# A change to a kernel

A Trainium2 kernel in raw Bass. Each change is traced through the code before it is run; then its result is given, and at the end why.

## The inputs

From the reference program:

~~~python
D_MODEL = 1024
BATCH = 1
SEQ = 256
DEPTH = 2
N_MIXERS = 2
HEAD_DIM = 64
N_HEADS = D_MODEL // HEAD_DIM
N_KV = 4
GQA = N_HEADS // N_KV
ROT_DIM = HEAD_DIM // 4
ROPE_THETA = 500000.0
NORM_EPS = 1e-6
Q_W = N_HEADS * HEAD_DIM
KV_W = N_KV * HEAD_DIM
CMP_LEN = 32
CMP_STRIDE = 16
CMP_HID = 4 * HEAD_DIM
SEL_BLOCK = 64
SEL_COUNT = 8
WINDOW = 256
NSA_Q_BLOCK = 32
NSA_IN = 2 * Q_W + 6 * KV_W + 3 * N_HEADS
MOBA_BLOCK = 256
MOBA_TOPK = 3
MOBA_Q_BLOCK = 8
MOBA_IN = 2 * Q_W + 2 * KV_W
N_A = (DEPTH + 1) // 2
N_B = DEPTH // 2
DEPTH_2 = 1
FFN_HIDDEN = 2816
FFN_RESIDUAL_WEIGHT = 0.5
MLA_HEADS = 8
MLA_NOPE_DIM = 64
MLA_ROPE_DIM = 32
MLA_V_DIM = 64
Q_LORA_RANK = 192
KV_LORA_RANK = 128
ROPE_THETA_2 = 10000.0
MAX_POS_OFFSET = 1024
FOX_HEADS = 8
FOX_HEAD_DIM = 64
FOX_WIDTH = FOX_HEADS * FOX_HEAD_DIM
FOX_BF_MIN = 1.0
FOX_BF_MAX = 6.0
MLA_WIDTH = MLA_HEADS * MLA_V_DIM
Q_BLOCK = 128
RMS_EPS = 1e-6
IN_WIDTH = sum(IN_SPLIT_SIZES)
_drawn_inputs = setup_inputs
def setup_inputs(seed=0):
    out = dict(first_inputs(seed))
    for name, value in second_inputs(seed + 1).items():
        if name != "x":
            out[name + "_2"] = value
    return out
def setup_inputs(seed=0):
    import zlib
    import numpy as np
    out = dict(_drawn_inputs(seed))
    spreads = {}
    factors = {'norm_g': 8.0,
     'ada_b': 5.153,
     'nsa_q_norm': 8.0,
     'nsa_k_norm': 8.0,
     'nsa_cmp_pe': 7.2,
     'nsa_cmp_b1': 8.0,
     'nsa_gate_b': 8.0,
     'moba_q_norm': 8.0,
     'moba_k_norm': 8.0,
     'ffn1_norm_2': 6.582,
     'mix_norm_2': 8.0,
     'mla_q_lat_norm_2': 8.0,
     'mla_kv_lat_norm_2': 22.754,
     'mla_q_nope_gain_2': 22.884,
     'mla_q_rope_gain_2': 27.446,
     'mla_k_nope_gain_2': 21.895,
     'mla_k_rope_gain_2': 32.736,
     'fox_q_gain_2': 8.0,
     'fox_k_gain_2': 8.0,
     'b_gate_2': 64.0,
     'ffn2_norm_2': 25.868}
    for name, (base, spread) in spreads.items():
        noise = np.random.default_rng([zlib.crc32(name.encode()), seed]).standard_normal(out[name].shape)
        drawn = base * np.exp(spread * noise) if base else spread * noise
        out[name] = __import__('jax').numpy.asarray(drawn.astype(out[name].dtype))
    for name, factor in factors.items():
        out[name] = (out[name] * factor).astype(out[name].dtype)
    return out
~~~

## The kernel

This version passes the check below. Parts that the changes do not touch are left out, as marked.

~~~python
import numpy as np
import concourse.bass as bass
from concourse import mybir
from concourse.alu_op_type import AluOpType as ALU
from contextlib import ExitStack
F32, F32R, I32 = mybir.dt.float32, mybir.dt.float32r, mybir.dt.int32
ACT = mybir.ActivationFunctionType
AX = mybir.AxisListType
P = 128
D = 1024
S = 256
TT = S // P
KT = D // P
HD = 64
# ... lines 15 to 44 left out
def unit_list():
    ada = lambda i, n0, n1: units_of([(f"ada{i}_{n}", KT, 512, False) for n in range(n0, n1)])
    ffn = lambda i: units_of([(f"ffn{i}_up{n}", KT, 512, True) for n in range(FT // 2)]
                             + [(f"ffn{i}_down{n}", FT, 512, True) for n in range(2)])
    one = lambda name, k=KT, n=512, split=True: units_of([(name, k, n, split)])
    two = lambda name, k=KT: one(f"{name}0", k) + one(f"{name}1", k)
    z, out, out2 = two("moba_z"), two("nsa_out"), two("moba_out")
    a, b = ada(0, 4, 6) + ada(1, 0, 4), ada(1, 4, 6)
# ... lines 53 to 59 stand in the diff
             + [kcvc[0]] + early[0:2] + [kcvc[1]] + early[2:4] + [kskw[0]] + early[4:6] + [kskw[1]] + early[6:8]
             + kcvc[2:] + kskw[2:] + heads
             + one("nsa_vsvw") + nsa
             + two("moba_q") + one("moba_kv") + z[:Z_FIRST] + moba
             + ffn(1)
             + one("mix_lat", KT, LAT) + one("fox_q") + one("fox_k") + one("fox_v")
             + one("mla_qn", 2) + one("mla_qr", 2, 256) + one("mla_kn", 1) + one("mla_v", 1)
             + two("gate_mla") + two("gate_fox") + two("br_fox", KT // 2) + two("br_mla", KT // 2) + two("mix_out")
             + ffn(2))
    units, at = [], 0
# ... lines 70 to 74 left out
    at, out = 0, {}
# ... lines 76 to 117 left out
    def at(self, key=0):
        return self.sem, self.values[key] if self.counted else 0
    def now(self):
        return self.sem, self.n
class Lane:
    def __init__(self, eng):
        self.eng, self.met = eng, {}
    def wait_ge(self, sem, value):
        if self.met.get(sem.name, 0) < value:
            self.eng.wait_ge(sem, value)
            self.met[sem.name] = value
class Rehearsal:
    def then_inc(self, sem, by):
        return self
    def wait_ge(self, sem, value):
        return self
# ... lines 134 to 138 left out
def program(nc, wts, cols_d, rows_d, const_d, pos_d, gate_bias_d, x_d, out_d):
    units, _ = unit_list()
    of, size = {}, {}
    for u, (name, _, _, n, _, kt, _) in enumerate(units):
# ... lines 143 to 147 left out
    with ctx:
# ... lines 149 to 151 left out
        def signal(name, by=1):
            signals.append(Signal(ctx.enter_context(nc.semaphore(name)), by))
            return signals[-1]
# ... lines 155 to 158 left out
        ada = sb("ada", [P, 2, 3 * KT])
        h_hi, h_lo = (sb(n, [P, KT, S], F32R) for n in ("h_hi", "h_lo"))
        scr = sb("scr", [P, TT, D])
# ... lines 162 to 165 left out
        tmp = [sb(f"tmp{i}", [P, 512]) for i in range(2)]
        banks = [ctx.enter_context(nc.psum_tensor(f"bank{i}", [P, 512], F32)) for i in range(8)]
# ... lines 168 to 219 left out
        o_hi, o_lo = (qs[:, :, :].rearrange("p (k i) s -> p i k s", i=2)[:, i, :, :] for i in range(2))
# ... lines 221 to 256 left out
        rounded, rested, streamed = (signal(n) for n in ("w_rounded", "w_rested", "w_streamed"))
        dve_step, act_step, pool_step = (signal(n) for n in ("dve_step", "act_step", "pool_step"))
        masks_done = signal("masks_done")
        filled, zeroed, cond_done, turns_reduced, cos_reduced, sin_done, cos_done, tables_done = (
            signal(n) for n in ("filled", "zeroed", "cond_done", "turns_reduced", "cos_reduced", "sin_done",
                                "cos_done", "tables_done"))
        ada_direct = signal("ada_direct")
        ada_scaled, ada_summed, ada_mac, ada_turned, ada_cols, ada_done, gate_row_done = (
# ... lines 265 to 272 stand in the diff
                                "heads_turned", "heads_placed", "mix_placed"))
        parity_even, parity_odd, tokens_paired, flat_done, cmp_used, gelu_done, cmp_down, kc_squared, kc_normed = (
            signal(n) for n in ("parity_even", "parity_odd", "tokens_paired", "flat_done", "cmp_used", "gelu_done",
                                "cmp_down", "kc_squared", "kc_normed"))
        kc_power, kc_doubled, kc_turned, kc_placed, vc_done, c_scored, c_masked, c_shifted, c_exped = (
            signal(n) for n in ("kc_power", "kc_doubled", "kc_turned", "kc_placed", "vc_done", "c_scored", "c_masked",
                                "c_shifted", "c_exped"))
        c_turned, pc_done, kc_rounded = signal("c_turned"), signal("pc_done"), signal("kc_rounded")
        gate_biased, gate_tanh, gates_turned, gates_done, z_tanh, z_done, v_done = (
            signal(n) for n in ("gate_biased", "gate_tanh", "gates_turned", "gates_done", "z_tanh", "z_done",
                                "v_done"))
        m_scored, m_reduced, shift_done, shift_first = (
            signal(n) for n in ("m_scored", "m_reduced", "shift_done", "shift_first"))
        scored, masked, shifted, exped, divided, p_turned, p_copied, valued = (
            signal(n) for n in ("scored", "masked", "shifted", "exped", "divided", "p_turned", "p_copied", "valued"))
        o_gated, o_rounded, o_rested, o_evicted, o_summed, o_turned, heads_rounded = (
            signal(n) for n in ("o_gated", "o_rounded", "o_rested", "o_evicted", "o_summed", "o_turned",
                                "heads_rounded"))
        y_gated, x_added, silu_done, act_done, a_rounded, a_rested = (
# ... lines 292 to 361 left out
        def head_items(w, scale, v0, kt0):
            return [dict(q=lambda t, h=h: q2_t[0:w, h, t * P:(t + 1) * P], k=lambda n, h=h: k2_t[0:w, h, 0:n],
                         v=lambda j, h=h: tokv2[:, j, v0 + h // 2 * P:v0 + (h // 2 + 1) * P], scale=scale,
                         out=o_acc[:, (h % 2) * S:(h % 2 + 1) * S],
                         close=kt0 + h // 2 if h % 2 else None, st=[stat(TT) for _ in range(4)])
                    for h in range(8)]
        mix_items = head_items(FK, 1.0, 512, 4) + head_items(MQ, MQ ** -0.5, 0, 0)
        parts = ((0, QL), (QL, KVL), (QL + KVL, MR))
        lat_ms, lat_rs = stat(TT * 3), stat(TT * 3)
# ... lines 371 to 377 stand in the diff
            return banks[4 + (kp if i == 0 else kp % 3)]
        def tensor(e):
            w = Lane(e)
            def linear(name, pair, lhs, ready, tokens_out, free, k0=0, late=lambda k: [], between=None):
                hi, lo = lhs
                kts, n = size[name]
                pb, k = pairs[pair], 0
                for j, u in enumerate(of[name]):
                    m, wh, wl = units[u][2], w_hi[place[u] % NSPLIT], w_lo[place[u] % NSPLIT]
                    w.wait_ge(*rounded.at(u))
                    w.wait_ge(*rested.at(u))
                    for kk in range(m):
                        for at in ready(k0 + k + kk):
                            w.wait_ge(*at)
                    if j == 0:
                        for at in free:
                            w.wait_ge(*at)
                    for t in range(TT if tokens_out else 0):
                        for kk, q, p in [(a, 0, b) for a in range(m) for b in range(2)] + [(a, 1, 0) for a in range(m)]:
                            xs = (hi, lo)[q][:, k0 + k + kk, t * P:(t + 1) * P]
                            for at in late(k + kk) if q else ():
                                w.wait_ge(*at)
                            mm = e.matmul(pb[t][:, 0:n], xs, (wh, wl)[p][:, kk * n:(kk + 1) * n],
                                          start=(k + kk == 0 and q == 0 and p == 0),
                                          stop=(k + kk == kts - 1 and q == 1))
                        mm.then_inc(*streamed((u, t)))
                        if between and t == 0:
                            between(j)
                    for kk in range(0 if tokens_out else m):
                        for b in range(n // P):
                            o = pb[b // 2][:, (b % 2) * S:(b % 2) * S + S]
                            xs = [z[:, k0 + k + kk, :] for z in (hi, lo)]
                            ws = [z[:, kk * n + b * P:kk * n + (b + 1) * P] for z in (wh, wl)]
                            for i, (p, q) in enumerate(((0, 0), (0, 1), (1, 0))):
                                mm = e.matmul(o, ws[p], xs[q], start=(k + kk == 0 and i == 0 and b % 2 == 0),
                                              stop=(k + kk == kts - 1 and i == 2 and (b % 2 == 1 or b == n // P - 1)),
                                              skip_group_check=True)
                    if not tokens_out:
                        mm.then_inc(*streamed((u, 1)))
                    k += m
                    yield j
            def whole(steps):
                for _ in steps:
                    pass
            def turn(bank, pieces):
                w.wait_ge(*eye_in.at())
                for o, src in pieces:
                    mm = e.transpose(bank[0:int(np.prod(src.shape[1:])), o:o + src.shape[0]], src, ident)
                return mm
            def ada_columns(c, bank, free):
                acc, n = ada_acc[(c // 2 if c < 4 else c) % 2], c % 6
                w.wait_ge(*eye_in.at())
                w.wait_ge(*(ada_mac.at((c, last_row[c])) if c < 4 else ada_summed.at((c, KT - 1))))
# ... lines 431 to 450 left out
            def norm_turns(i, free, kps=range(KT // 2)):
                for kp in kps:
# ... lines 453 to 456 left out
                    turn(b, [(kk * S + t * P, scr[:, t, (2 * kp + kk) * P:(2 * kp + kk + 1) * P])
                             for kk in range(2) for t in range(TT)]).then_inc(*x_turned((i, kp)))
            def plain_turns(i, kps, stage, free):
                for kp in kps:
# ... lines 461 to 463 left out
                    w.wait_ge(*(free[kp] if kp < 3 else h_rested.at((i, 1))))
                    turn(b, [(kk * S + t * P, x[:, t, (2 * kp + kk) * P:(2 * kp + kk + 1) * P])
                             for kk in range(2) for t in range(TT)]).then_inc(*x_turned((i, kp)))
            def h_of(i):
                return lambda k: [z.at((i, k, 1) if i == 1 else (i, k)) for z in (h_rounded, h_rested)]
            def q_turns(name, p2, bank, free):
                w.wait_ge(*hn_roped.at((name, 1, 0)))
                w.wait_ge(*hn_scaled.at((name, 1, 0)))
                w.wait_ge(*free)
                c0 = int(name[-1]) * 512 + p2 * 2 * P
                turn(bank, [((pp * TT + tt) * P, tokq[:, tt, c0 + pp * P:c0 + (pp + 1) * P])
                            for pp in range(2) for tt in range(TT)]).then_inc(*heads_turned((name, p2)))
            def k_turns(name, br, bank, free):
                w.wait_ge(*hn_roped.at((name, 1, len(hn[name]["parts"]) - 1)))
                w.wait_ge(*hn_scaled.at((name, 1, len(hn[name]["parts"]) - 1)))
                w.wait_ge(*free)
                turn(bank, [((g2 * TT + tt) * P, tokk[:, tt, br * S + g2 * P:br * S + (g2 + 1) * P])
                            for g2 in range(2) for tt in range(TT)]).then_inc(*heads_turned((name, br)))
# ... lines 482 to 519 left out
            def maxima_scores(s, n, free):
# ... lines 521 to 524 left out
                w.wait_ge(*heads_placed.at(("nsa_kskw", 1) if s == "nsa" else ("moba_kv", 0)))
# ... lines 526 to 555 left out
            def pair_attention(s, v_ready, bank_free, hook):
                n, ov = len(slots[s]), values_of(s)
                def values(i, x):
                    it, p = slots[s][i]["items"][x], soft_t[x]
                    w.wait_ge(*exped.at((s, i, x, 1)))
# ... lines 561 to 576 left out
                for i in range(n + 3):
# ... lines 578 to 586 left out
                    if pr is not None:
                        w.wait_ge(*(o_summed.at((s, i - 2)) if s == "nsa" else o_gated.at((s, pr))))
# ... lines 589 to 648 left out
            for i in range(2):
                w.wait_ge(*parity_even.at(1))
                w.wait_ge(*parity_odd.at(1))
                w.wait_ge(*ada_done.at((0, 1)))
                w.wait_ge(*spread.at((0, 1 + i)))
# ... lines 654 to 670 left out
            for k in compress_up(1, banks[2], gelu_done.at((0, 1))):
                if k == 8:
                    w.wait_ge(*kc_doubled.at())
                    w.wait_ge(*kc_normed.at())
                    turn(banks[5], [(0, kc2[:, :, :].rearrange("p a d -> p (a d)"))]).then_inc(*kc_turned())
# ... lines 676 to 694 left out
            for j in linear("nsa_z1", 1, (h_hi, h_lo), h_of(0), False, [m_reduced.at(("nsa", 6))]):
                for n in range(12 + 2 * j, 14 + 2 * j) if j < 3 else ():
                    maxima_scores("nsa", n, filling_free("nsa", n, first))
                if j < 2:
                    compressed_scores(j, (banks[5], banks[6]),
                                      (c_masked.at(0) if j else m_reduced.at(("nsa", 9)),))
                if j == 2:
                    ada_columns(4, banks[0], z_done.at(("nsa_z0", 1)))
                if j == 3:
# ... lines 704 to 710 stand in the diff
                w.wait_ge(*rounded.at(u))
                w.wait_ge(*rested.at(u))
                for at in free:
                    w.wait_ge(*at)
                for kk in range(m):
                    xs = [z[:, k + kk, t * P:(t + 1) * P] for z in (hi, lo)]
                    ws = [z[:, kk * n:(kk + 1) * n] for z in (wh, wl)]
                    for i, (q, p) in enumerate(((0, 0), (0, 1), (1, 0))):
                        if q == 1 or i == 0:
                            w.wait_ge(*ready(k + kk, t)[q])
# ... lines 721 to 726 stand in the diff
                if i == 1:
                    ada_columns(5, banks[0], pc_done.at(1))
                if i in (1, 2, 3):
                    for n in range(16 + 2 * i, 18 + 2 * i):
# ... lines 731 to 779 stand in the diff
                            [hn_scaled.at(("moba_kv", 1, 0)), v_done.at(("moba", 1))]):
                for n in range(max(4 * j - 4, 0), 4 * j):
                    maxima_scores("moba", n, filling_free("moba", n, first))
            outs2 = [linear("moba_out0", 1, (o_hi, o_lo), o_two("moba"), True, [z_done.at(("moba_z1", 1))]),
                     linear("moba_out1", 0, (o_hi, o_lo), o_two("moba"), True,
                            [o_rested.at(("moba", 3)), o_evicted.at(("moba", 3))])]
            def moba_hook(i):
# ... lines 787 to 829 left out
            for j in linear("fox_q", 1, (h_hi, h_lo), h_of(3), True, [x_added.at(("ffn1", 1, 1))]):
                if j == 3:
                    w.wait_ge(*const_in.at())
                    w.wait_ge(*f_done.at())
                    w.wait_ge(*h_rested.at((3, 3)))
# ... lines 835 to 838 left out
                    w.wait_ge(*diag_done.at((3, 1)))
                    e.matmul(b[:, S:2 * S], ones, diag[:, :, :].rearrange("p t s -> p (t s)"), start=True,
                             stop=True).then_inc(*f_summed())
            for j in linear("fox_k", 0, (h_hi, h_lo), h_of(3), True, [lat_in.at(1)]):
                if j == 1:
                    for i, (c0, n, _) in enumerate(lat_cols):
# ... lines 845 to 848 left out
                        turn(b, [(tt * P, lat[:, tt, c0:c0 + n]) for tt in range(TT)]).then_inc(*lat_turned(i))
# ... lines 850 to 915 left out
        def scalar(e):
            w = Lane(e)
            ahead = [0]
            def rounds(u, more=3):
                while ahead[0] <= min(u + more, len(units) - 1):
                    v = ahead[0]
                    ahead[0] += 1
                    if v in place:
                        i, c = place[v], units[v][2] * units[v][3]
                        w.wait_ge(*fetched[v % NRAW].at(v))
                        if i >= NSPLIT:
                            w.wait_ge(*streamed.at((split[i - NSPLIT], 1)))
                        e.activation(w_hi[i % NSPLIT][:, 0:c], raw[v % NRAW][:, 0:c],
                                     ACT.Copy).then_inc(*rounded(v))
            def copy(out, src, **more):
                return e.activation(out, src, ACT.Copy, **more)
            def square_half(i, t, j, *after):
                for at in after:
                    w.wait_ge(*at)
                w.wait_ge(*squared.now())
                e.activation(squares[:, t, :], x[:, t, j * 512:(j + 1) * 512], ACT.Square, scale=D ** -0.5,
                             accum_out=halves[i][:, j * TT + t:j * TT + t + 1]).then_inc(*squared((i, t, j)))
            def norm_scales(i, *after):
                w.wait_ge(*norm_power.at(i))
                for at in after:
                    w.wait_ge(*at)
                for j in range(2):
                    for t in range(TT):
                        half = slice(j * 512, (j + 1) * 512)
                        copy(scr[:, t, half], x[:, t, half], scale=norm_rs[i][:, t:t + 1]).then_inc(*x_scaled((i, j, t)))
            def norm_spreads(kps):
                sc, sh = ada[:, 0, KT:2 * KT], ada[:, 0, 0:KT]
                for kp in kps:
                    w.wait_ge(*ada_cols.at(kp // 2))
                    w.wait_ge(*ada_done.at((0, kp // 2)))
                    w.wait_ge(*x_turned.at((0, kp)))
                    for kk in range(2):
                        k = 2 * kp + kk
                        e.activation(h_hi[:, k, :], turned_x(0, kp)[:, kk * S:(kk + 1) * S], ACT.Identity,
                                     bias=sh[:, k:k + 1], scale=sc[:, k:k + 1]).then_inc(*h_rounded((0, k)))
                    if kp > 1:
                        w.wait_ge(*h_rested.at((0, 2 * kp - 3)))
# ... lines 958 to 961 left out
                    act.then_inc(*spread((0, kp)))
            def norm_rounds(i, kps=range(KT // 2), scale=None):
                for kp in kps:
                    k = 2 * kp
                    for kk in range(2):
                        w.wait_ge(*cols_in.at())
                        w.wait_ge(*x_turned.at((i, kp)))
                        copy(h_hi[:, k + kk, :], turned_x(i, kp)[:, kk * S:(kk + 1) * S],
                             scale=scale[:, k + kk:k + kk + 1]).then_inc(*h_rounded((i, k + kk)))
            def head_squares(name, *after):
# ... lines 972 to 975 left out
                for tt in range(TT):
# ... lines 977 to 979 left out
                    e.activation(by_head(squares[:, tt, 0:c], d), by_head(h["pair"][tt][:, 0:c], d), ACT.Square,
                                 scale=rs_head[:, tt:tt + 1] if name.startswith("fox") else
# ... lines 982 to 991 left out
            def copied_squares(name, *after):
# ... lines 993 to 997 left out
                for tt in range(TT):
                    w.wait_ge(*(keys_copied if name == "mla_kn" else hn_copied).at((name, tt)))
                    e.activation(by_head(squares[:, tt, 0:c], d), dst(tt), ACT.Square,
                                 scale=d ** -0.5).then_inc(*hn_squared((name, tt)))
            def q_places(name, gain, p2, bank):
# ... lines 1003 to 1005 left out
                for i, here in enumerate(HALVES):
                    copy(qs[here, h:h + 4, :].rearrange("p (k i) s -> p i k s", i=2)[:, i, :, :],
                         bank[here, :].rearrange("p (k s) -> p k s", k=2),
                         scale=col(gain)[here, :]).then_inc(*heads_rounded((name, p2, i)))
            def k_places(name, gain, br, bank):
                w.wait_ge(*heads_turned.at((name, br)))
                for i, here in enumerate(HALVES):
                    for there in HALVES:
                        copy(kh[there, :, br, :].rearrange("p (k i) s -> p i k s", i=2)[:, i, :, :],
                             bank[here, :].rearrange("p (k s) -> p k s", k=2),
                             scale=col(gain)[here, :]).then_inc(*heads_rounded((name, br, i)))
            def scale_chunk(c, j):
# ... lines 1018 to 1020 left out
                for kk in range(units[u][2]):
# ... lines 1022 to 1025 left out
                    copy(ada_acc[c % 2][:, :] if k == 0 else src, src,
                         scale=cond[:, k:k + 1]).then_inc(*ada_scaled((c, k)))
            def z_half(name, pair, i):
# ... lines 1029 to 1032 left out
                e.activation(v[:, :], pairs[pair][i][:, :], ACT.Tanh, scale=0.5).then_inc(*z_tanh((name, i)))
# ... lines 1034 to 1036 left out
            def first_shifts(s):
                for x_, it in enumerate(slots[s][0]["items"]):
                    w.wait_ge(*m_reduced.at(last_filling(s, it["heads"][1])))
# ... lines 1040 to 1043 left out
            def pair_attention(s, hook):
                n = len(slots[s])
                for i in range(n + 3):
                    for x in range(2 if i < n else 0):
# ... lines 1048 to 1050 left out
                        e.activation(soft_t[x][:, 0:2 * S], banks[4 + x][:, :], ACT.Exp,
                                     scale=HD ** -0.5).then_inc(*exped((s, i, x, 0)))
                        w.wait_ge(*scored.at((s, i, x, 1)))
                        e.activation(soft_t[x][:, 2 * S:3 * S], banks[6][:, x * S:(x + 1) * S], ACT.Exp,
                                     scale=HD ** -0.5).then_inc(*exped((s, i, x, 1)))
                    hook(i, 0)
                    pr = slots[s][i - 2]["close"] if 0 <= i - 2 < n else None
                    if pr is not None:
                        w.wait_ge(*(o_gated if s == "nsa" else o_turned).at((s, pr)))
                        src = gated[:, :, :] if s == "nsa" else banks[0][:, :].rearrange("p (k s) -> p k s", k=2)
                        copy(o_hi[:, 2 * pr:2 * pr + 2, :], src).then_inc(*o_rounded((s, pr)))
                    hook(i, 1)
            def attention(s, items, sm, pt, hook):
                n = len(items)
                for i in range(n + 6):
# ... lines 1066 to 1078 left out
                    if 0 <= i - 1 < n:
                        j = i - 1
                        m, it = sm[j % 4], items[j]
                        _, ng, su, _ = it["st"]
                        w.wait_ge(*shifted.at((s, j)))
                        for t, (c0, c1) in enumerate(((0, P), (P, 3 * P))):
                            e.activation(m[:, c0:c1], m[:, c0:c1], ACT.Exp, bias=ng[:, t:t + 1], scale=it["scale"],
                                         accum_out=su[:, t:t + 1]).then_inc(*exped((s, j, t)))
# ... lines 1087 to 1117 left out
            for tt in range(TT):
                w.wait_ge(*streamed.at((of["nsa_kcvc"][-1], tt)))
                w.wait_ge(*parity_even.at(tt))
                copy(by_parity[:, tt, :, 1, :], by_head(pairs[0][tt][:, :], HD),
                     scale=con("parity")[:, 1:2]).then_inc(*parity_odd(tt))
# ... lines 1123 to 1135 left out
            def gelu(i):
# ... lines 1137 to 1139 left out
                for j in range(2):
                    e.activation(hid[:, i, j, :, 0:NCMP], banks[2][:, j * P:j * P + NB].rearrange(
                        "p (g n) -> p g n", g=NKV), ACT.Gelu_apprx_tanh,
                        bias=col(f"b1_{i}")[:, j:j + 1]).then_inc(*gelu_done((i, j)))
# ... lines 1144 to 1163 left out
            e.activation(gate_lin[:, :], gate_lin[:, :], ACT.Tanh, scale=0.5).then_inc(*gate_tanh())
# ... lines 1165 to 1185 left out
            def compressed_weights(tt):
                w.wait_ge(*c_shifted.at(tt))
                dst = scr[:, tt, 512:1024].rearrange("p (r g a n) -> p g r a n", r=4, g=2, a=2)
                for gp in range(2):
                    e.activation(dst[:, gp, :, :, :],
                                 scr[:, tt, gp * S:(gp + 1) * S].rearrange("p (r a n) -> p r a n", r=4, a=2),
                                 ACT.Exp, scale=HD ** -0.5).then_inc(*c_exped((tt, gp)))
# ... lines 1193 to 1209 left out
            def nsa_hook(i, step):
                if step == 0 and i == 0:
                    compressed_copy(1, banks[0])
                    z_half("nsa_z1", 1, 0)
                    z_half("nsa_z1", 1, 1)
                if step == 1 and i < 8:
                    for k in (2 * i, 2 * i + 1):
# ... lines 1217 to 1224 stand in the diff
                w.wait_ge(*c_turned.at(1))
                for j in range(2):
                    half = slice(j * 512, (j + 1) * 512)
# ... lines 1228 to 1256 stand in the diff
            head_squares("moba_q0", squared.at((1, 1, 1)))
            for u in of["moba_q1"]:
                rounds(u)
            head_squares("moba_q1", hn_summed.at(("moba_q0", 1)))
            for u in of["moba_kv"]:
                rounds(u)
            for tt in range(TT):
                w.wait_ge(*streamed.at((of["moba_kv"][-1], tt)))
# ... lines 1265 to 1298 left out
            def feed_forward(f, i, p0):
                a_hi, _ = ffn_a[f]
# ... lines 1301 to 1326 left out
            for tt in range(TT):
                w.wait_ge(*streamed.at((of["mix_lat"][-1], tt)))
                w.wait_ge(*norm_power.at(3))
                copy(lat[:, tt, :], pairs[0][tt][:, 0:LAT], scale=norm_rs[3][:, tt:tt + 1]).then_inc(*lat_in(tt))
            w.wait_ge(*squared.at((3, 1, 1)))
# ... lines 1332 to 1336 left out
            for j, u in enumerate(of["fox_q"]):
                rounds(u)
                if j == 1:
# ... lines 1340 to 1343 left out
                    e.activation(s1, s1, ACT.Ln, bias=1.0).then_inc(*f_logged())
# ... lines 1345 to 1353 left out
            def mix_places(name, dst, w_, h, bank, gain, *after):
# ... lines 1355 to 1358 left out
                copy(dst[0:w_, h:h + 2, :].rearrange("p k t -> p (k t)"), bank[0:w_, :],
                     scale=gain[0:w_, :]).then_inc(*mix_placed((name, h)))
# ... lines 1361 to 1368 left out
            for tt in range(TT):
                w.wait_ge(*streamed.at((of["fox_v"][-1], tt)))
                copy(tokv2[:, tt, 512:1024], pairs[1][tt][:, :],
                     scale=norm_rs[3][:, tt:tt + 1]).then_inc(*v_done(("fox", tt)))
# ... lines 1373 to 1389 left out
            def gate_tanhs(j):
                w.wait_ge(*half_b_done.at())
                for k in range(4 * j, 4 * j + 4):
                    w.wait_ge(*g_scaled.at((j, k % 4 // 2)))
                    e.activation(gate2[:, k, :], gate2[:, k, :], ACT.Tanh, bias=half_b[:, k:k + 1],
                                 scale=0.5).then_inc(*g_tanh(k))
# ... lines 1396 to 1411 left out
            for j in range(2):
                for i in range(2):
# ... lines 1414 to 1418 left out
                    copy(h_hi[:, k:k + 2, :], v, scale=0.5).then_inc(*m_rounded(k // 2))
            residual("mix", ["mix_out0", "mix_out1"], 4, hn_summed.at(("mla_kn", 1)), col("ffn2"))
            feed_forward(2, 4, 0)
        def vector(e):
            w = Lane(e)
            ahead = [0]
            def rests(u, more=2):
                while ahead[0] <= min(u + more, len(units) - 1):
                    v = ahead[0]
                    ahead[0] += 1
                    if v in place:
                        i, c = place[v], units[v][2] * units[v][3]
                        w.wait_ge(*rounded.at(v))
                        e.tensor_tensor(w_lo[i % NSPLIT][:, 0:c], raw[v % NRAW][:, 0:c],
                                        w_hi[i % NSPLIT][:, 0:c].bitcast(F32), ALU.subtract).then_inc(*rested(v))
# ... lines 1434 to 1437 left out
            def norm_means(i):
                for t in range(TT):
                    for j in range(2):
                        w.wait_ge(*squared.at((i, t, j)))
                e.scalar_tensor_tensor(norm_ms[i], halves[i][:, 0:TT], EPS, halves[i][:, TT:2 * TT], ALU.add,
                                       ALU.add).then_inc(*norm_mean(i))
# ... lines 1444 to 1446 left out
            def norm_diag(i):
                w.wait_ge(*const_in.at())
                w.wait_ge(*norm_power.at(i))
                for t in range(TT):
                    e.tensor_scalar(diag[:, t, :], ident, norm_rs[i][:, t:t + 1], None,
                                    ALU.mult).then_inc(*diag_done((i, t)))
            def spread_rests(*kps):
                for kp in kps:
                    w.wait_ge(*h_rounded.at((0, 2 * kp + 1)))
                    w.wait_ge(*spread.at((0, kp)))
                    e.tensor_tensor(h_lo[:, 2 * kp:2 * kp + 2, :], tmp[kp % 2][:, :].rearrange("p (k t) -> p k t", k=2),
                                    h_hi[:, 2 * kp:2 * kp + 2, :].bitcast(F32),
                                    ALU.subtract).then_inc(*h_rested((0, 2 * kp), (0, 2 * kp + 1)))
            def norm_rests(i, gain, ks=range(KT)):
                for k in ks:
                    b = banks[4 + k // 2 % 3][:, (k % 2) * S:(k % 2 + 1) * S]
                    w.wait_ge(*h_rounded.at((i, k | 1)))
                    e.scalar_tensor_tensor(h_lo[:, k, :], b, gain[:, k:k + 1], h_hi[:, k, :].bitcast(F32), ALU.mult,
                                           ALU.subtract).then_inc(*h_rested((i, k)))
# ... lines 1466 to 1626 left out
            def attention(s, items, sm, hook):
                n, mask = len(items), con("causal")
                w.wait_ge(*const_in.at())
                for i in range(n + 6):
# ... lines 1631 to 1636 left out
                    if 0 <= i - 1 < n:
                        j = i - 1
                        it, bank, m = items[j], banks[4 + j % 2], sm[j % 4]
                        mx, ng, _, _ = it["st"]
# ... lines 1641 to 1647 left out
                    if 0 <= i - 2 < n:
                        _, _, su, rc = items[i - 2]["st"]
# ... lines 1650 to 1653 left out
                        e.tensor_scalar(ng, mx, -it["scale"], None, ALU.mult).then_inc(*shifted((s, j)))
# ... lines 1655 to 1868 left out
            def nsa_hook(i, step_):
                if step_ == 1 and i == 0:
                    compressed_factors(0)
                    compressed_factors(1)
                    z_products("nsa_z1", 1, 1, 0)
                    z_products("nsa_z1", 1, 1, 1)
                if step_ == 1 and i == 2:
                    ada_column(5, banks[0])
                if step_ == 1 and i in (1, 2, 3):
# ... lines 1878 to 1883 stand in the diff
                    rests(of["nsa_out0"][i // 2 - 1], 0)
                if step_ == 1 and i == 8:
                    rests(of["nsa_out1"][1], 0)
            pair_attention("nsa", nsa_hook)
            for at in (gate_row_done.at(5), z_done.at(("nsa_z1", 1)), x_in.at()):
                w.wait_ge(*at)
            def half_gated(j, tt):
                w.wait_ge(*streamed.at((of[f"nsa_out{j}"][-1], tt)))
                if j:
                    w.wait_ge(*x_added.at(("nsa", 0, tt)))
                e.tensor_tensor(tmp[tt][:, :], pairs[1 + j][tt][:, :], gate_row[:, j * 512:(j + 1) * 512],
                                ALU.mult).then_inc(*y_gated(("nsa", j, tt)))
            def half_added(j, tt):
                o = x[:, tt, j * 512:(j + 1) * 512]
                w.wait_ge(*y_gated.at(("nsa", j, tt)))
                e.tensor_tensor(o, o, tmp[tt][:, :], ALU.add).then_inc(*x_added(("nsa", j, tt)))
            def tile_mean(t):
                for j in range(2):
                    w.wait_ge(*squared.at((1, t, j)))
# ... lines 1903 to 1916 stand in the diff
                k, here = 2 * kp, slice(t * P, (t + 1) * P)
                w.wait_ge(*h_rounded.at((1, k, t)))
                e.tensor_tensor(h_lo[:, k:k + 2, here], tmp[t][:, kp % 2 * S:(kp % 2 + 1) * S].rearrange(
# ... lines 1920 to 1955 stand in the diff
            for j, u in enumerate(of["moba_q1"]):
                rests(u)
                if j == 0:
                    head_sums("moba_q0")
                if j == 3:
                    head_scales("moba_q0")
            for j, u in enumerate(of["moba_kv"]):
# ... lines 1963 to 2179 left out
        def gpsimd(e):
# ... lines 2181 to 2185 left out
            def rope(v, cs, sn, n, dim, done, key, *after):
                half = dim // 2
# ... lines 2188 to 2299 left out
        def sync(e):
            w = Lane(e)
            def fetch(u):
                _, _, m, n, _, _, at = units[u]
# ... lines 2304 to 2337 left out
            for j in range(2):
                for tt in range(TT):
                    half = slice(j * 512, (j + 1) * 512)
# ... lines 2341 to 2343 left out
        for engine in (tensor, scalar, vector, gpsimd, sync):
# ... lines 2345 to 2404 left out
    for name, k, m, n, _, _, at in units:
# ... lines 2406 to 2451 left out
    at = np.arange(NKV)[:, None] * CPAD + np.arange(NCMP)[None, :]
# ... lines 2453 to 2469 left out
~~~

## The check

Each version is built for the chip and then run in the instruction-level simulator with its race detector on. The run must end, and the outputs must be finite and agree with the reference within bounds. A version can fail by a data race, a semaphore race, a deadlock, NaN or inf, wrong values, a read of memory that it has not written, or a refusal by the build. The simulator fills memory that was never written with NaN and refuses most reads of bytes that still belong to an earlier tile.

## Change 1, to the kernel above

~~~diff
--- before.py
+++ after.py
@@ -53,7 +53,7 @@
     heads = one("nsa_q0") + one("cmp_w1_0", CJ, 256, False) + one("nsa_q1")
     heads += one("nsa_gate", KT, P) + one("cmp_w1_1", CJ, 256, False)
     nsa = (in_turn(one("nsa_z0") + one("nsa_z1"), a[:8]) + a[8:14] + out[0:1] + a[14:18] + out[1:2] + a[18:22]
-           + out[2:3] + a[22:] + out[4:6] + out[3:4] + out[6:])
+           + out[2:3] + a[22:] + out[4:7] + out[3:4] + out[7:])
     moba = in_turn(b[:3], z[Z_FIRST:]) + b[3:] + out2[0:3] + out2[4:5] + out2[3:4] + out2[5:]
     early, kcvc, kskw = ada(0, 1, 2) + ada(0, 3, 4), one("nsa_kcvc"), one("nsa_kskw")
     order = (ada(0, 0, 1) + ada(0, 2, 3)
@@ -265,8 +265,8 @@
             signal(n) for n in ("ada_scaled", "ada_summed", "ada_mac", "ada_turned", "ada_cols", "ada_done",
                                 "gate_row_done"))
         x_scaled, keys_copied = signal("x_scaled"), signal("keys_copied")
-        squared, norm_mean, norm_power, diag_done, x_turned, modulated, spread, h_rounded, h_rested = (
-            signal(n) for n in ("squared", "norm_mean", "norm_power", "diag_done", "x_turned", "modulated",
+        squared, norm_mean, norm_power, diag_done, x_turned, modulated, act_modulated, spread, h_rounded, h_rested = (
+            signal(n) for n in ("squared", "norm_mean", "norm_power", "diag_done", "x_turned", "modulated", "act_modulated",
                                 "h_spread", "h_rounded", "h_rested"))
         hn_copied, hn_squared, hn_summed, hn_power, hn_scaled, hn_roped, heads_turned, heads_placed, mix_placed = (
             signal(n) for n in ("hn_copied", "hn_squared", "hn_summed", "hn_power", "hn_scaled", "hn_roped",
@@ -371,7 +371,7 @@
         lat_v = (tmp[0], tmp[1], tmp[0])
         lat_cols = ((0, P, col("q_lat")[:, 0:1]), (P, QL - P, col("q_lat")[:, 1:2]), (QL, KVL, col("kv_lat")))
         def turned_tile(t, kp):
-            return banks[((6, 7), (4, 5))[t][kp // 2]], kp % 2 * S
+            return banks[((6, 7, 0, 1), (4, 5, 6, 7))[t][kp]]
         direct = {0: (), 1: (3,), 2: (0,), 3: ()}
         last_row = {0: KT - 1, 1: KT - 3, 2: KT - 1, 3: KT - 1}
         def turned_x(i, kp):
@@ -704,7 +704,6 @@
                     compressed_turns(0, banks[1], z_done.at(("nsa_z0", 1)))
             o_of = lambda s: lambda k: [o_rounded.at((s, k)), o_rested.at((s, k))]
             o_two = lambda s: lambda k: [o_rounded.at((s, k // 2)), o_rested.at((s, k // 2))]
-            outs = [linear("nsa_out1", 2, (o_hi, o_lo), o_two("nsa"), True, [exped.at(("nsa", 7, 1, 1))])]
             def tile_products(name, j, t, pair, lhs, ready, *free):
                 (hi, lo), (kts, n), u = lhs, size[name], of[name][j]
                 m, k, wh, wl = units[u][2], units[u][1], w_hi[place[u] % NSPLIT], w_lo[place[u] % NSPLIT]
@@ -721,6 +720,9 @@
                         mm = e.matmul(pairs[pair][t][:, 0:n], xs[q], ws[p], start=(k + kk == 0 and i == 0),
                                       stop=(k + kk == kts - 1 and i == 2))
                 mm.then_inc(*streamed((u, t)))
+            def out_products(half, j, t):
+                free = [exped.at(("nsa", 7, 1, 1))] if half else [z_done.at(("nsa_z1", 1)), m_reduced.at(("nsa", 23))]
+                tile_products(f"nsa_out{half}", j, t, 1 + half, (o_hi, o_lo), lambda k, _: o_two("nsa")(k), *free)
             def nsa_hook(i):
                 if i == 0:
                     compressed_turns(1, banks[0], gate_row_done.at(4))
@@ -731,49 +733,48 @@
                         maxima_scores("nsa", n, filling_free("nsa", n, first))
                 for t in range(TT):
                     if i in ((4, 6, 8), (5, 7, 8))[t]:
-                        tile_products("nsa_out0", i // 2 - 2, t, 1, (o_hi, o_lo),
-                                      lambda k, _: o_two("nsa")(k), z_done.at(("nsa_z1", 1)), m_reduced.at(("nsa", 23)))
+                        out_products(0, i // 2 - 2, t)
                 if i in (4, 6):
                     ada_columns(4 + i // 2, banks[0], o_gated.at(("nsa", i // 2 - 2)))
                 if i in (8, 10):
                     ada_columns(4 + i // 2, banks[6], ada_cols.at(8) if i == 10 else exped.at(("nsa", 7, 1, 1)))
-                if i in (9, 10):
-                    next(outs[0])
+                for j, t in {9: ((0, 0), (0, 1)), 10: ((1, 0), (2, 0))}.get(i, ()):
+                    out_products(1, j, t)
             pair_attention("nsa", [v_done.at(("nsa", 1)), zeroed.at(3), pc_done.at(1)],
                            [[[m_reduced.at(("nsa", 17)), c_masked.at(1)]] * 3, [m_reduced.at(("nsa", 17)), pc_done.at(0)],
                             lambda pr: ada_cols.at(5 + min(pr, 2)) if pr else gate_row_done.at(5)], nsa_hook)
             def tile_turns(t, free):
                 for kp in range(KT // 2):
                     w.wait_ge(*x_scaled.at((1, kp // 2, t)))
-                    w.wait_ge(*free[kp // 2])
-                    turn(turned_tile(t, kp)[0], [(turned_tile(t, kp)[1] + kk * P,
-                                                  scr[:, t, (2 * kp + kk) * P:(2 * kp + kk + 1) * P])
-                                                 for kk in range(2)]).then_inc(*x_turned((1, t, kp)))
-            for t in range(TT):
-                for half, j in ((0, 3), (1, 2), (1, 3)):
-                    tile_products(f"nsa_out{half}", j, t, 1 + half, (o_hi, o_lo), lambda k, _: o_two("nsa")(k))
+                    w.wait_ge(*free[kp])
+                    turn(turned_tile(t, kp), [(kk * P, scr[:, t, (2 * kp + kk) * P:(2 * kp + kk + 1) * P])
+                                              for kk in range(2)]).then_inc(*x_turned((1, t, kp)))
+            for half, j, t in ((0, 3, 0), (1, 3, 0), (1, 1, 1), (1, 2, 1), (0, 3, 1)):
+                out_products(half, j, t)
             def residual(s, names, first_pair, lhs, ready, free, i=None, turned=()):
                 for j, name in enumerate(names):
                     for step in linear(name, (first_pair + j) % 2, lhs, ready, True, free[j]):
                         if i and j == 1 and step == 1:
                             plain_turns(i, (0, 1), s, turned)
-            tile_turns(0, [ada_cols.at(9), o_evicted.at(("nsa", 7))])
+            tile_turns(0, [ada_cols.at(9), o_evicted.at(("nsa", 7)), o_gated.at(("nsa", 3)), o_evicted.at(("nsa", 7))])
+            out_products(1, 3, 1)
             h_tile = lambda k, t: [h_rounded.at((1, k, t)), h_rested.at((1, k, t))]
             for t in range(TT):
                 for j in range(4):
                     if t == 0 and j == 3:
-                        tile_turns(1, [y_gated.at(("nsa", 1, 0)), y_gated.at(("nsa", 1, 1))])
+                        tile_turns(1, [y_gated.at(("nsa", 1, 0)), y_gated.at(("nsa", 1, 1)), modulated.at((1, 0, 0)),
+                                       act_modulated.at((1, 0, 1))])
                     tile_products("moba_q0", j, t, 1, (h_hi, h_lo), h_tile, y_gated.at(("nsa", 0, 1)))
-            whole(linear("moba_q1", 0, (h_hi, h_lo), h_of(1), True, [o_gated.at(("nsa", 3)), ada_cols.at(9)]))
+            whole(linear("moba_q1", 0, (h_hi, h_lo), h_of(1), True, [modulated.at((1, 0, 2)), act_modulated.at((1, 0, 3))]))
             whole(linear("moba_kv", 1, (h_hi, h_lo), h_of(1), True, [hn_scaled.at(("moba_q0", 1, 0))]))
             for j in linear("moba_z0", 0, (h_hi, h_lo), h_of(1), True, [hn_scaled.at(("moba_q1", 1, 0))]):
                 if j == 1:
-                    q_turns("moba_q0", 0, banks[5], modulated.at((1, 1, 3)))
-                    q_turns("moba_q0", 1, banks[6], modulated.at((1, 1, 3)))
+                    q_turns("moba_q0", 0, banks[5], act_modulated.at((1, 1, 3)))
+                    q_turns("moba_q0", 1, banks[6], act_modulated.at((1, 1, 3)))
                 if j == 2:
-                    q_turns("moba_q1", 0, banks[4], modulated.at((1, 1, 3)))
+                    q_turns("moba_q1", 0, banks[4], act_modulated.at((1, 1, 3)))
                     q_turns("moba_q1", 1, banks[5], heads_placed.at(("moba_q0", 0)))
-            k_turns("moba_kv", 0, banks[7], modulated.at((1, 1, 3)))
+            k_turns("moba_kv", 0, banks[7], act_modulated.at((1, 1, 3)))
             first = {0: heads_placed.at(("moba_q0", 1)), 1: heads_placed.at(("moba_kv", 0)),
                      2: heads_placed.at(("moba_q1", 0)), 3: heads_placed.at(("moba_q1", 1))}
             for j in linear("moba_z1", 1, (h_hi, h_lo), h_of(1), True,
@@ -1217,8 +1218,8 @@
                         scale_chunk(6 + k // 4, k % 4)
                 if step == 1 and i in (2, 4, 6):
                     rounds(of["nsa_out0"][i // 2 - 1], 0)
-                if step == 1 and i == 7:
-                    rounds(of["nsa_out0"][3], 0)
+                if step == 1 and i in (7, 8):
+                    rounds(of[f"nsa_out{i - 7}"][3], 0)
             pair_attention("nsa", nsa_hook)
             def tile_scales(t):
                 w.wait_ge(*norm_power.at((1, t)))
@@ -1228,29 +1229,42 @@
                     copy(scr[:, t, half], x[:, t, half], scale=norm_rs[1][:, t:t + 1]).then_inc(*x_scaled((1, j, t)))
             def tile_round(t, kp):
                 k, here = 2 * kp, slice(t * P, (t + 1) * P)
-                w.wait_ge(*modulated.at((1, t, kp)))
+                w.wait_ge(*(act_modulated if kp % 2 else modulated).at((1, t, kp)))
                 copy(h_hi[:, k:k + 2, here], tmp[t][:, kp % 2 * S:(kp % 2 + 1) * S].rearrange(
                     "p (k t) -> p k t", k=2)).then_inc(*h_rounded((1, k, t), (1, k + 1, t)))
+            def tile_modulate(t, kp):
+                bank = turned_tile(t, kp)
+                w.wait_ge(*ada_cols.at(6 + kp // 2))
+                w.wait_ge(*ada_done.at((1, kp // 2)))
+                w.wait_ge(*x_turned.at((1, t, kp)))
+                if kp > 1:
+                    w.wait_ge(*h_rested.at((1, 2 * kp - 3, t)))
+                for kk in range(2):
+                    k, o = 2 * kp + kk, kp % 2 * S + kk * P
+                    mod = e.activation(tmp[t][:, o:o + P], bank[:, kk * P:(kk + 1) * P], ACT.Identity,
+                                       bias=ada[:, 1, k:k + 1], scale=ada[:, 1, KT + k:KT + k + 1])
+                mod.then_inc(*act_modulated((1, t, kp)))
             q0, free_squares = of["moba_q0"], hn_summed.at(("nsa_q1", 1))
-            rounds(of["nsa_out1"][3], 0)
             rounds(q0[0], 0)
             square_half(1, 0, 0, free_squares, x_added.at(("nsa", 0, 0)))
             square_half(1, 0, 1, x_added.at(("nsa", 1, 0)))
             rounds(q0[1], 0)
             tile_scales(0)
+            tile_modulate(0, 1)
             tile_round(0, 0)
+            tile_round(0, 1)
             square_half(1, 1, 0, x_added.at(("nsa", 0, 1)))
             rounds(q0[2], 0)
-            tile_round(0, 1)
+            tile_modulate(0, 3)
+            tile_round(0, 2)
+            tile_round(0, 3)
             square_half(1, 1, 1, x_added.at(("nsa", 1, 1)))
             rounds(q0[3], 0)
-            tile_round(0, 2)
             tile_scales(1)
-            tile_round(0, 3)
-            tile_round(1, 0)
-            tile_round(1, 1)
-            tile_round(1, 2)
-            tile_round(1, 3)
+            for kp in (1, 3):
+                tile_modulate(1, kp)
+                tile_round(1, kp - 1)
+                tile_round(1, kp)
             rounds(of["moba_q1"][0], 0)
             for u in of["moba_q0"]:
                 rounds(u)
@@ -1878,6 +1892,10 @@
                     maxima("nsa", *range(16 + 2 * i, 18 + 2 * i))
                 if step_ == 1 and i == 8:
                     rests(of["nsa_out1"][0], 0)
+                if step_ == 0 and i == 9:
+                    rests(of["nsa_out1"][2], 0)
+                if step_ == 1 and i == 9:
+                    rests(of["nsa_out0"][3], 0)
                 if step_ == 1 and i in (4, 6, 8, 10):
                     ada_column(4 + i // 2, banks[6 if i > 6 else 0])
                 if step_ == 1 and i in (3, 5, 7):
@@ -1903,14 +1921,14 @@
                 e.scalar_tensor_tensor(norm_ms[1][:, t:t + 1], halves[1][:, t:t + 1], EPS,
                                        halves[1][:, TT + t:TT + t + 1], ALU.add, ALU.add).then_inc(*norm_mean((1, t)))
             def tile_modulate(t, kp):
-                bank, at = turned_tile(t, kp)
+                bank = turned_tile(t, kp)
                 w.wait_ge(*ada_done.at((1, kp // 2)))
-                w.wait_ge(*x_turned.at((1, t, kp | 1)))
+                w.wait_ge(*x_turned.at((1, t, kp)))
                 if kp > 1:
                     w.wait_ge(*h_rested.at((1, 2 * kp - 3, t)))
                 for kk in range(2):
                     k, o = 2 * kp + kk, kp % 2 * S + kk * P
-                    mod = e.tensor_scalar(tmp[t][:, o:o + P], bank[:, at + kk * P:at + (kk + 1) * P],
+                    mod = e.tensor_scalar(tmp[t][:, o:o + P], bank[:, kk * P:(kk + 1) * P],
                                           ada[:, 1, KT + k:KT + k + 1], ada[:, 1, k:k + 1], ALU.mult, ALU.add)
                 mod.then_inc(*modulated((1, t, kp)))
             def tile_rest(t, kp):
@@ -1920,36 +1938,31 @@
                     "p (k t) -> p k t", k=2), h_hi[:, k:k + 2, here].bitcast(F32),
                                 ALU.subtract).then_inc(*h_rested((1, k, t), (1, k + 1, t)))
             q0 = of["moba_q0"]
-            rests(q0[0], 0)
+            rests(of["nsa_out1"][3], 0)
             half_gated(0, 0)
             half_added(0, 0)
+            rests(q0[0], 0)
             half_gated(1, 0)
             half_added(1, 0)
-            half_gated(0, 1)
             tile_mean(0)
-            half_added(0, 1)
             rests(q0[1], 0)
             tile_modulate(0, 0)
+            half_gated(0, 1)
+            tile_rest(0, 0)
+            tile_rest(0, 1)
+            half_added(0, 1)
+            rests(q0[2], 0)
+            tile_modulate(0, 2)
             half_gated(1, 1)
-            tile_rest(0, 0)
+            tile_rest(0, 2)
             half_added(1, 1)
-            tile_modulate(0, 1)
-            tile_modulate(0, 2)
-            tile_rest(0, 1)
-            rests(q0[2], 0)
+            tile_rest(0, 3)
             tile_mean(1)
-            tile_rest(0, 2)
-            tile_modulate(0, 3)
             rests(q0[3], 0)
-            tile_rest(0, 3)
-            tile_modulate(1, 0)
-            tile_modulate(1, 1)
-            tile_rest(1, 0)
-            tile_rest(1, 1)
-            tile_modulate(1, 2)
-            tile_modulate(1, 3)
-            tile_rest(1, 2)
-            tile_rest(1, 3)
+            for kp in (0, 2):
+                tile_modulate(1, kp)
+                tile_rest(1, kp)
+                tile_rest(1, kp + 1)
             rests(of["moba_q1"][0], 0)
             for u in of["moba_q0"]:
                 rests(u)
~~~

### Trace

1. Hunks in order.
 - `nsa` unit order becomes out0_0, out0_1, out0_2, out1_0, out1_1, out1_2, out0_3, out1_3.
 - New signal `act_modulated`.
 - `turned_tile` gives one bank per kp: tile 0 in banks 6, 7, 0, 1; tile 1 in banks 4, 5, 6, 7.
 - Tensor: `outs` goes and `out_products` wraps `tile_products`. Hook 9 runs out1_0 for both t, and hook 10 runs out1_1 t0 and out1_2 t0. The tail is (0,3,0), (1,3,0), (1,1,1), (1,2,1), (0,3,1), `tile_turns(0)`, (1,3,1). Bank waits of `tile_turns`, `moba_q1`, `q_turns` and `k_turns` change.
 - Scalar: out1_3 is rounded at hook 8, and odd kp is modulated on ScalarE.
 - Vector: rests are added at i == 9, only even kp is modulated, and the tail is reordered.

2. Does any out group start or accumulate wrongly? `start=(k + kk == 0 and i == 0)` and `stop` at kts-1. For t=0 of out1 the order is units 0, 1, 2, 3; for t=1 it is 0, 1, 2, 3 with (1,3,1) last. out0 t=1 is 0, 1, 2, then (0,3,1). Each bank holds one group, and `tile_turns(0)` touches 6, 7, 0, 1 while bank 5 still has its group open. The Trainium skill's PSUM page puts the bit clearing per bank, so bank 5 keeps its bits.

3. Are the split slots enough? At (1,3,0), units out1_1, out1_2, out0_3 and out1_3 are all live: four. NSPLIT's value is left out, but the old `moba_q0` loop runs j = 0..3 for t=0 before t=1, so four units are live there as well and NSPLIT is at least 4. Take 4, the tightest.
 - At scalar i=7, out0_3 waits `streamed` (out0_2, 1), issued at tensor hook 8. That needs o_rounded 2 (scalar i=7, before `hook(i, 1)`) and out0_2 rested (vector i=7). The visible waits meet.
 - At scalar i=8, out1_3 waits (out1_0, 1), issued at tensor hook 9. That needs out1_0 rested at vector i=8 and o_rounded 0; before the hook, tensor waits `o_summed` 7. The printed scalar loop gives only exps and o_rounded, and exps for slot 7 are finished at i=7. The vector loop body is left out, but `o_summed` 7 has to precede o_gated 3, and scalar's o_rounded 3 waits on that. No visible edge returns to scalar i=9.

4. Raw slots: the fetch waits and NRAW are left out. With four, out0_3 replaces the last ada unit, scaled by scalar just before. out1_3 replaces out1_0, rested at vector i=8. Neither needs scalar to pass its own blocked place.

5. Vector rests: out1_2 at i=9 step 0, out0_3 at step 1, out1_3 first in the tail. `rests` walks `ahead` in order, so even an absent step 0 is covered by step 1. Tensor hook 10 needs out1_2 rested, and vector i=9 needs nothing visible from tensor hook 10.

6. Tail, walked across engines with NSPLIT=4.
 - Tensor (0,3,0) and (1,3,0) complete, then (1,1,1) frees q0_0, (1,2,1) frees q0_1 and (0,3,1) frees q0_2.
 - Vector: rests out1_3, half (0,0), rests q0_0 (scalar rounds it first), half (1,0), `tile_mean(0)` after both squares, rests q0_1, `tile_modulate(0, 0)`.
 - Scalar: squares of tile 0, q0_1, `tile_scales(0)`, `tile_modulate(0, 1)` on x_turned (1,0,1), round 0, round 1.
 - Vector: `half_gated(0, 1)` on (out0_3, 1), issued before the turns; rests 0 and 1; add; rests q0_2. Scalar rounds q0_2 after x_added (0,1), which vector has already issued.
 - Vector modulates (0,2); scalar modulates (0,3) after h_rested 3, then rounds 2 and 3. Vector `half_gated(1, 1)` waits (out1_3, 1), which follows only the turns.
 - q0_3 waits the same unit. `tile_mean(1)` needs squared (1,1,1), whose x_added (1,1) precedes it. `tile_scales(1)` follows.
 - Tensor does q0 t=0 for j=0..2, then turns tile 1. No cycle.

7. Tile 1 pairs: scalar (1,1) then round 0 needs vector (1,0), and rests 0 and 1 follow. Scalar (1,3) needs h_rested (1,3,1), given by rest 1 of tile 1. Vector (1,2) needs h_rested (1,1,1). Both meet.

8. `tmp` hazards now that ScalarE writes it. `tmp[0][:, 256:512]` was last read by `half_added(1, 0)`; scalar has waited x_added (1,0) in `square_half(1, 0, 1, ...)`. For tile 1, `square_half(1, 1, 1, ...)` waits x_added (1,1). Kp=3 rewrites that half after h_rested 3, which follows both rest 1 and round 1. Vector's kp=2 rewrites columns 0..255 after its own rest 0, which waited round 0. Ordered.

9. Banks of tile 0: bank 6 waits ada_cols 9, bank 7 waits o_evicted 7, bank 0 waits o_gated 3. Is bank 1 free? `values_of` is left out. Old `moba_q1` wrote pair 0 after nothing more than o_gated 3, ada_cols 9 and the earlier o_evicted 7, and the new turn waits o_evicted 7 too. No bank 1 reader beyond that is printed.

10. Tile 1: banks 4 and 5 wait y_gated (1,0) and (1,1), bank 6 waits `modulated` (1,0,0), bank 7 `act_modulated` (1,0,1). `moba_q1` on banks 0 and 1 waits `modulated` (1,0,2) and `act_modulated` (1,0,3). Each wait names the real reader. One bank per kp also makes x_turned (1,t,kp) enough without `kp | 1`, since tensor's next turn goes elsewhere.

11. `q_turns(..., banks[6], act_modulated.at((1, 1, 3)))` looks short: bank 6 is read by VectorE at kp=2, and scalar (1,3) waits only h_rested 3, so it may finish before vector (1,2). Can tensor overwrite early? `moba_q0` t=1 has already waited h_rounded (1,4,1), and the round behind it waited `modulated` (1,1,2). Bank 4 closes through h_rounded (1,0,1).

12. ScalarE operands: PSUM in, SBUF fp32 out, `[P,1]` bias and scale, the form `norm_spreads` already uses. `ada` columns: chunks 6 and 7 are shift, and `ada_cols.at(6 + kp // 2)` with `ada_done` (1, kp//2) covers both. The two activations' ranges are read by `tile_round` after the second's increment, and ScalarE's queue is strict FIFO. The new signal adds one semaphore; the total cannot be formed.

13. Weighing: no fault is found. The riskiest access is the bank 6 turn in step 11, closed by the h_rounded wait of `tile_products`; next come bank 1 and the scalar block at hook 8, partly resting on omitted lines. The forecast is a pass, with a deadlock the leading alternative.

Verdict before the run: it passes the check (chance of passing: 84 in 100).

### Result

The version passed the check. It also gave the right result on a Trainium2 chip.

## Why change 1 passed

A near version failed with a data race:

~~~text
PsumBankConflict: PSUM bank conflict (core 0): Activation READ(bank6) and the earlier DVE READ(bank6) both use PSUM bank 6, partitions 0-31, and nothing orders them: the earlier instruction is DVE instruction #312 and engine Activation is only synchronized with DVE instructions through #309.
[cut]
~~~

From that version to this one:

~~~diff
--- before.py
+++ after.py
@@ -372,5 +372,5 @@
         lat_cols = ((0, P, col("q_lat")[:, 0:1]), (P, QL - P, col("q_lat")[:, 1:2]), (QL, KVL, col("kv_lat")))
         def turned_tile(t, kp):
-            return banks[((6, 7), (4, 5))[t][kp // 2]], kp % 2 * S
+            return banks[((6, 7, 0, 1), (4, 5, 6, 7))[t][kp]]
         direct = {0: (), 1: (3,), 2: (0,), 3: ()}
         last_row = {0: KT - 1, 1: KT - 3, 2: KT - 1, 3: KT - 1}
@@ -747,8 +747,7 @@
                 for kp in range(KT // 2):
                     w.wait_ge(*x_scaled.at((1, kp // 2, t)))
-                    w.wait_ge(*free[kp // 2])
-                    turn(turned_tile(t, kp)[0], [(turned_tile(t, kp)[1] + kk * P,
-                                                  scr[:, t, (2 * kp + kk) * P:(2 * kp + kk + 1) * P])
-                                                 for kk in range(2)]).then_inc(*x_turned((1, t, kp)))
+                    w.wait_ge(*free[kp])
+                    turn(turned_tile(t, kp), [(kk * P, scr[:, t, (2 * kp + kk) * P:(2 * kp + kk + 1) * P])
+                                              for kk in range(2)]).then_inc(*x_turned((1, t, kp)))
             for half, j, t in ((0, 3, 0), (1, 3, 0), (1, 1, 1), (1, 2, 1), (0, 3, 1)):
                 out_products(half, j, t)
@@ -758,5 +757,5 @@
                         if i and j == 1 and step == 1:
                             plain_turns(i, (0, 1), s, turned)
-            tile_turns(0, [ada_cols.at(9), o_evicted.at(("nsa", 7))])
+            tile_turns(0, [ada_cols.at(9), o_evicted.at(("nsa", 7)), o_gated.at(("nsa", 3)), o_evicted.at(("nsa", 7))])
             out_products(1, 3, 1)
             h_tile = lambda k, t: [h_rounded.at((1, k, t)), h_rested.at((1, k, t))]
@@ -764,7 +763,8 @@
                 for j in range(4):
                     if t == 0 and j == 3:
-                        tile_turns(1, [y_gated.at(("nsa", 1, 0)), y_gated.at(("nsa", 1, 1))])
+                        tile_turns(1, [y_gated.at(("nsa", 1, 0)), y_gated.at(("nsa", 1, 1)), modulated.at((1, 0, 0)),
+                                       act_modulated.at((1, 0, 1))])
                     tile_products("moba_q0", j, t, 1, (h_hi, h_lo), h_tile, y_gated.at(("nsa", 0, 1)))
-            whole(linear("moba_q1", 0, (h_hi, h_lo), h_of(1), True, [o_gated.at(("nsa", 3)), ada_cols.at(9)]))
+            whole(linear("moba_q1", 0, (h_hi, h_lo), h_of(1), True, [modulated.at((1, 0, 2)), act_modulated.at((1, 0, 3))]))
             whole(linear("moba_kv", 1, (h_hi, h_lo), h_of(1), True, [hn_scaled.at(("moba_q0", 1, 0))]))
             for j in linear("moba_z0", 0, (h_hi, h_lo), h_of(1), True, [hn_scaled.at(("moba_q1", 1, 0))]):
@@ -1234,5 +1234,5 @@
                     "p (k t) -> p k t", k=2)).then_inc(*h_rounded((1, k, t), (1, k + 1, t)))
             def tile_modulate(t, kp):
-                bank, at = turned_tile(t, kp)
+                bank = turned_tile(t, kp)
                 w.wait_ge(*ada_cols.at(6 + kp // 2))
                 w.wait_ge(*ada_done.at((1, kp // 2)))
@@ -1242,5 +1242,5 @@
                 for kk in range(2):
                     k, o = 2 * kp + kk, kp % 2 * S + kk * P
-                    mod = e.activation(tmp[t][:, o:o + P], bank[:, at + kk * P:at + (kk + 1) * P], ACT.Identity,
+                    mod = e.activation(tmp[t][:, o:o + P], bank[:, kk * P:(kk + 1) * P], ACT.Identity,
                                        bias=ada[:, 1, k:k + 1], scale=ada[:, 1, KT + k:KT + k + 1])
                 mod.then_inc(*act_modulated((1, t, kp)))
@@ -1922,12 +1922,12 @@
                                        halves[1][:, TT + t:TT + t + 1], ALU.add, ALU.add).then_inc(*norm_mean((1, t)))
             def tile_modulate(t, kp):
-                bank, at = turned_tile(t, kp)
+                bank = turned_tile(t, kp)
                 w.wait_ge(*ada_done.at((1, kp // 2)))
-                w.wait_ge(*x_turned.at((1, t, kp | 1)))
+                w.wait_ge(*x_turned.at((1, t, kp)))
                 if kp > 1:
                     w.wait_ge(*h_rested.at((1, 2 * kp - 3, t)))
                 for kk in range(2):
                     k, o = 2 * kp + kk, kp % 2 * S + kk * P
-                    mod = e.tensor_scalar(tmp[t][:, o:o + P], bank[:, at + kk * P:at + (kk + 1) * P],
+                    mod = e.tensor_scalar(tmp[t][:, o:o + P], bank[:, kk * P:(kk + 1) * P],
                                           ada[:, 1, KT + k:KT + k + 1], ada[:, 1, k:k + 1], ALU.mult, ALU.add)
                 mod.then_inc(*modulated((1, t, kp)))
~~~

ScalarE now modulates odd `kp` while VectorE modulates even `kp`, with no wait from one to the other for kp 0 against 1. Both read transposed data from PSUM. The Trainium skill's PSUM page counts two engines reading one bank and quadrant at the same time as a collision, reads against reads included.

What keeps it right is `return banks[((6, 7, 0, 1), (4, 5, 6, 7))[t][kp]]`. Tile 0 puts kp 0 to 3 in banks 6, 7, 0, 1, and tile 1 in 4, 5, 6, 7, so within a tile no bank has two modulating engines.

The near version kept `[kp // 2]` with offset `kp % 2 * S`, so kp 0 and 1 of tile 0 shared bank 6. Its message names an Activation read of bank 6 against DVE read #312, with Activation synchronized only through #309. The pair is likely ScalarE's `tile_modulate(0, 1)` and VectorE's `tile_modulate(0, 0)`.

The wider spread brings new reuses, each with a wait. Tile 1 takes bank 6 after `modulated.at((1, 0, 0))` and bank 7 after `act_modulated.at((1, 0, 1))`. `moba_q1` takes its pair after `modulated.at((1, 0, 2))` and `act_modulated.at((1, 0, 3))`. In the kernel before the change VectorE alone modulated, so sharing a bank by `kp // 2` brought in no second engine.

The trace in hindsight. The forecast was right. Step 10 came nearest the deciding point: it checked the reuse waits and one bank per kp. It credited the split only with making `x_turned` enough and never asked whether ScalarE and VectorE read one bank together, which is the hazard the near version hit.

Step 9 is false where it says old `moba_q1` wrote pair 0 "after nothing more than o_gated 3, ada_cols 9 and the earlier o_evicted 7". The tensor queue had also waited `y_gated` (0,1), (1,0) and (1,1), and the `h_of(1)` values. Bank 1's earlier readers rest on left-out lines. Steps 3 and 4 leaned on unprinted NSPLIT, NRAW and loop bodies; the pass settles their deadlock doubt for this build.

To carry over. When work on one PSUM bank is split between ScalarE and VectorE, check reads against reads: each engine needs its own bank (or quadrant) or a wait between them. Then check that every newly used bank waits for the engine that last read it.
